# A change to a kernel

A Trainium2 kernel in Tile for eight cores. Each change is traced through the code before it is run; then its result is given, and at the end why.

## The inputs

From the reference program:

~~~python
D_MODEL = 1024
BATCH = 1
SEQ = 1024
DEPTH = 1
N_MIXERS = 4
EPS = 1e-6
POOL_WINDOWS = (2, 4, 8, 16)
POOL_GROUP = D_MODEL // len(POOL_WINDOWS)
S5_GROUP = 16
S5_GROUPS = D_MODEL // S5_GROUP
S5_STATE = 64
S5_DT_MIN = 1e-3
S5_DT_MAX = 1e-1
LRU_WIDTH = D_MODEL
LRU_BLOCKS = 4
LRU_BLOCK = LRU_WIDTH // LRU_BLOCKS
LRU_CONV = 4
LRU_C = 8.0
SB_HEADS = 16
SB_HEAD_DIM = D_MODEL // SB_HEADS
SB_Q_BLOCK = 128
FFN_HIDDEN = 2816
FFN_CONV = 3
kernel_name = "interleaved_pool_s5_rglru_stickbreak_trunk"
~~~

The reference program's inputs, by name, type and shape, before any split over the cores:

~~~text
x: bfloat16 [1, 1024, 1024]
norm_mix_g: bfloat16 [1, 1024]
norm_ffn_g: bfloat16 [1, 1024]
pool_w: bfloat16 [1, 4, 256, 256]
pool_b: bfloat16 [1, 1024]
pool_scale: bfloat16 [1, 1024]
s5_lam_re: bfloat16 [0, 64, 64]
s5_lam_im: bfloat16 [0, 64, 64]
s5_log_dt: bfloat16 [0, 64]
s5_b_re: bfloat16 [0, 64, 64, 16]
s5_b_im: bfloat16 [0, 64, 64, 16]
s5_c_re: bfloat16 [0, 64, 16, 64]
s5_c_im: bfloat16 [0, 64, 16, 64]
s5_d: bfloat16 [0, 1024]
s5_w_out: bfloat16 [0, 1024, 2048]
s5_b_out: bfloat16 [0, 2048]
lru_w_in: bfloat16 [0, 1024, 2048]
lru_conv_w: bfloat16 [0, 4, 1024]
lru_conv_b: bfloat16 [0, 1024]
lru_w_a: bfloat16 [0, 4, 256, 256]
lru_b_a: bfloat16 [0, 1024]
lru_w_x: bfloat16 [0, 4, 256, 256]
lru_b_x: bfloat16 [0, 1024]
lru_lam: bfloat16 [0, 1024]
lru_w_out: bfloat16 [0, 1024, 1024]
sb_w_qkv: bfloat16 [0, 1024, 3072]
sb_q_g: bfloat16 [0, 64]
sb_k_g: bfloat16 [0, 64]
sb_w_o: bfloat16 [0, 1024, 1024]
ffn_w_in: bfloat16 [1, 1024, 5632]
ffn_conv_w: bfloat16 [1, 3, 5632]
ffn_conv_b: bfloat16 [1, 5632]
ffn_w_out: bfloat16 [1, 2816, 1024]
~~~

## The kernel

This version passes the check below.

~~~python
import numpy as np
import ml_dtypes
import concourse.bass as bass
from concourse import mybir
from concourse.libnrt import (
    PhysicalAddress,
    get_dma_mask_from_physical,
    logical_to_physical_core_id,
)
BF = mybir.dt.bfloat16
F32 = mybir.dt.float32
ALU = mybir.AluOpType
AF = mybir.ActivationFunctionType
WINDOWS = (2, 4, 8, 16)
EPS = 1e-6
P = 128
D = 1024
T = 256
TH = T + 2
HALO = 17
BW = 143
KT = D // P
NH = 1408
NJ = NH // P
HID = 2816
NODE = 128
NWARM = 34
NPOST = 2
def input_shard_spec():
    return {}
def _band(first):
    b = np.zeros((P, 4, BW), np.float32)
    for gi, w in enumerate(WINDOWS):
        for t in range(BW):
            cnt = min(w, t + 1) if first else w
            for s in range(max(0, t - w + 1), min(t, P - 1) + 1):
                b[s, gi, t] += 1.0 / cnt
            if t < P:
                b[t, gi, t] -= 1.0
    return b
def _halo():
    b = np.zeros((P, 4, HALO), np.float32)
    for gi, w in enumerate(WINDOWS):
        for i in range(HALO):
            s = i - HALO
            for j in range(HALO):
                t = j - 2
                if t - w + 1 <= s <= t:
                    b[i, gi, j] += 1.0 / w
                if s == t:
                    b[i, gi, j] -= 1.0
    return b
CB = 2 * BW
CK = CB
CH = CK + 2 * 15
CI = CH + 2 * HALO
CS = CI + P
CW = CS + 2
CM = CW + 4 * NJ
CCOLS = CM + 2
def _table():
    inner, first, halo = _band(False), _band(True), _halo()
    tab = np.zeros((2, 2, P, CCOLS), np.float32)
    for v, band in enumerate((first, inner)):
        for h in range(2):
            t, gs = tab[v, h], slice(2 * h, 2 * h + 2)
            t[:, :CB] = band[:, gs].reshape(P, CB)
            t[:, CK:CH] = inner[:, gs, :15].reshape(P, 30)
            if v:
                t[:, CH:CI] = halo[:, gs].reshape(P, 2 * HALO)
                t[HALO - 2, CS] = t[HALO - 1, CS + 1] = 1.0
            else:
                t[:, CM:] = -1.0
            t[:, CI:CS] = np.eye(P)
            for k in range(2):
                for s in range(2):
                    for j in range(NJ):
                        t[44 * k + 22 * s + NJ * h + j, CW + (2 * k + s) * NJ + j] = 1.0
    return tab.reshape(4 * P, CCOLS).astype(ml_dtypes.bfloat16)
def kernel(tc, ins, outs):
    nc = tc.nc
    ET = mybir.EngineType
    x = ins["x"][0]
    out = outs[0][0]
    w_in = ins["ffn_w_in"][0]
    w_out = ins["ffn_w_out"][0]
    conv_w = ins["ffn_conv_w"][0]
    conv_b = ins["ffn_conv_b"][0]
    tab_d = nc.inline_tensor(_table(), name="pool_bands")
    with (
        tc.sbuf_pool(name="const", bufs=1) as cp,
        tc.sbuf_pool(name="work", bufs=4) as wp,
        tc.psum_pool(name="ps", bufs=6) as pp,
        tc.psum_pool(name="pso", bufs=2) as po,
    ):
        xt = [[cp.tile([P, 512], BF, name=f"x{t}_{o}") for o in range(2)] for t in range(2)]
        xh = cp.tile([P, 512], BF, name="xh")
        nc.vector.memset(xh[:], 0.0)
        xq = cp.tile([4 * HALO, 256], BF, name="xq")
        tab = cp.tile([P, CCOLS], BF, name="tab")
        pw = cp.tile([P, 4, 256], BF, name="pw")
        pscb = cp.tile([P, 512], BF, name="pscb")
        vec = cp.tile([16, P], BF, name="vec")
        cw = [cp.tile([8 * NJ, P], BF, name=f"cw{i}") for i in range(2)]
        chunks = [(0, 2), (2, 4), (4, 6), (6, 8), (8, 11)]
        wit = {
            (s, a, o): cp.tile([P, 4, (b - a) * P], BF, name=f"wi{s}_{a}_{o}") for a, b in chunks for s in range(2) for o in range(2)}
        wi = {}
        for a, b in chunks:
            for s in range(2):
                for j in range(a, b):
                    for k in range(KT):
                        wi[s, j, k] = wit[s, a, k // 4][:, k % 4, (j - a) * P : (j - a + 1) * P]
        wo = [cp.tile([P, NJ, 512], BF, name=f"wo{o}") for o in range(2)]
        pieces = [(0, 0, 256), (0, 256, 512), (1, 0, 256), (1, 256, 384), (1, 384, 512)]
        npc = len(pieces)
        gtile = [cp.tile([P, 8, 256], BF, name=f"gath{i}") for i in range(4)]
        gath = [g[:] for g in gtile[:3]] + [gtile[3][:, :, i * P : (i + 1) * P] for i in range(2)]
        hid = cp.tile([P, NJ, T], BF, name="hid")
        hidp = cp.tile([P, NJ, T], BF, name="hidp")
        dT = [cp.tile([P, 2, TH], BF, name=f"dT{i}") for i in range(2)]
        pwf = [cp.tile([P, 2, 256], BF, name=f"pwf{i}") for i in range(2)]
        x1g = [cp.tile([P, 2, TH], BF, name=f"x1g{i}") for i in range(4)]
        sqs = [cp.tile([P, TH], BF, name=f"sqs{i}") for i in range(2)]
        ones = cp.tile([P, P], BF, name="ones")
        epst = cp.tile([P, 1], F32, name="epst")
        def load_wi(arm, a, b, o, s):
            half = arm.logical % 2
            r0, c0 = (half ^ o) * 512, s * HID + half * NH
            nc.sync.dma_start(
                out=wit[s, a, o][:], in_=w_in[r0 : r0 + 512, c0 + a * P : c0 + b * P].rearrange("(k p) f -> p k f", p=P))
        nc.scalar.preload_act_table_set("abs_reciprocal_sqrt_and_small")
        for arm in tc.SwitchCoreId([ET.SP], n=NODE):
            r = arm.logical % 8
            t0, half = r // 2 * T, r % 2
            v0 = (2 * (t0 > 0) + half) * P
            h0 = t0 - HALO if t0 else 0
            q = nc.sync
            cols = [slice((half ^ o) * 512, (half ^ o) * 512 + 512) for o in range(2)]
            with tc.manual_schedule(engines={ET.SP}):
                for t in range(2):
                    for o in range(2):
                        q.dma_start(out=xt[t][o][:], in_=x[t0 + t * P : t0 + (t + 1) * P, cols[o]])
                q.dma_start(out=tab[:], in_=tab_d[v0 : v0 + P, :])
                q.dma_start(out=xh[0:32, :], in_=x[h0 : h0 + 32, cols[0]])
                q.dma_start(out=pscb[:], in_=ins["pool_scale"][0:1, cols[0]].broadcast_to([P, 512]))
                q.dma_start(out=pw[:], in_=ins["pool_w"][0, 2 * half : 2 * half + 2].rearrange("g (k p) d -> p (g k) d", p=P))
                for o in range(2):
                    for s in range(2):
                        load_wi(arm, 0, 2, o, s)
                taps_d = conv_w.rearrange("k (t p) -> (k t) p", p=P)
                q.dma_start(out=cw[0][:], in_=taps_d[0 : 8 * NJ, :])
                q.dma_start(out=cw[1][: 4 * NJ, :], in_=taps_d[8 * NJ :, :])
                q.dma_start(out=cw[1][4 * NJ :, :], in_=conv_b.rearrange("(t p) -> t p", p=P))
                load_wi(arm, 2, 4, 0, 0)
        with tc.manual_schedule(engines={ET.Pool}):
            for arm in tc.SwitchCoreId([ET.Pool], n=NODE):
                c0 = arm.logical % 2 * 512
                h0 = max(arm.logical % 8 // 2 * T - HALO, 0)
                q = nc.gpsimd
                q.dma_start(out=xq[:], in_=x[h0 : h0 + HALO, :].rearrange("s (q f) -> (s q) f", q=4))
                for i, nm in enumerate(("norm_mix_g", "norm_ffn_g", "pool_scale", "pool_b")):
                    q.dma_start(out=vec[4 * i : 4 * i + 4, :], in_=ins[nm][0, c0 : c0 + 512].rearrange("(k p) -> k p", p=P))
        nc.vector.memset(ones[:], 1.0 / D)
        nc.vector.memset(epst[:], EPS)
        hchunks = [(0, 8), (8, 10), (10, 11)]
        nh = len(hchunks)
        with tc.collective(
            replica_groups=[list(range(8))],
            shared_outs=[hidp[:], x1g[2][:], x1g[3][:], sqs[1][:]] + [g[:] for g in gtile],
            sems=nh + npc + 1 + 3,
        ) as cc, tc.manual_schedule(engines={ET.PE, ET.Activation, ET.DVE, ET.Pool}):
            ident = tab[:, CI:CS]
            def pair():
                return [pp.tile([P, 512], F32, name="ps")[:, 0:TH] for _ in range(2)]
            def to_partner(items):
                for arm in tc.SwitchCoreId([ET.Pool], n=NODE):
                    ph = arm.pa.phys
                    pa = PhysicalAddress.from_phys(ph ^ 1)
                    for dst, src, sem in items:
                        cc.remote_dma(
                            dst, src, remote_sem=sem, pid=pa.pnc, routing_id=pa.rid,
                            dma_engine_mask=get_dma_mask_from_physical(ph, ph ^ 1))
            wps = pp.tile([P, 512], F32, name="ps")
            def warm(n):
                for i in range(n):
                    nc.tensor.matmul(wps[:, 0:P], ones[:], ones[:], start=True, stop=True)
            ssd = cp.tile([P, 3], F32, name="ssd")
            ssa = cp.tile([P, 3], F32, name="ssa")
            sst = cp.tile([P, 3], F32, name="sst")
            rr = cp.tile([P, 3], F32, name="rr")
            nc.vector.memset(ssd[:], 0.0)
            nc.vector.memset(ssa[:], 0.0)
            b1 = cp.tile([P, 2, BW], BF, name="b1")
            b2 = cp.tile([P, 2, P], BF, name="b2")
            b0 = cp.tile([P, 2, HALO], BF, name="b0")
            nc.vector.memset(b0[:], 0.0)
            band = tab[:, 0:CB].rearrange("p (g t) -> p g t", g=2)
            def ssq_a(c, n, xa):
                sqa = wp.tile([P, 512], BF, name="sqa")
                nc.scalar.activation(sqa[:n], xa, AF.Square, accum_out=ssa[:n, c : c + 1])
            def ssq_d(c, n, xd):
                sqd = wp.tile([P, 512], BF, name="sqd")
                nc.vector.scalar_tensor_tensor(
                    out=sqd[:n], in0=xd, scalar=1.0, in1=xd, op0=ALU.mult, op1=ALU.mult, accum_out=ssd[:n, c : c + 1])
            ssq = cp.tile([4 * HALO, 1], F32, name="ssq")
            selq = cp.tile([4 * HALO, HALO], F32, name="selq")
            sqq = wp.tile([P, 256], BF, name="sqq")
            nc.gpsimd.memset(selq[:], 1.0)
            nc.gpsimd.affine_select(
                out=selq[:], in_=selq[:], pattern=[[-4, HALO]], compare_op=ALU.is_ge, fill=0.0, base=0, channel_multiplier=1)
            nc.gpsimd.affine_select(
                out=selq[:], in_=selq[:], pattern=[[4, HALO]], compare_op=ALU.is_ge, fill=0.0, base=3, channel_multiplier=-1)
            ssq_a(0, P, xt[0][0][:])
            nc.scalar.activation(sqq[: 4 * HALO], xq[:], AF.Square, accum_out=ssq[:])
            ssq_d(0, P, xt[0][1][:])
            nc.gpsimd.tensor_add(sst[:, 0:1], ssd[:, 0:1], ssa[:, 0:1])
            warm(NWARM - 7)
            psq = wps[:HALO, 256:257]
            nc.tensor.matmul(psq, selq[:], ssq[:], start=True, stop=True, skip_group_check=True)
            warm(7)
            ssq_a(2, P, xt[1][0][:])
            ssq_d(2, P, xt[1][1][:])
            nc.vector.tensor_add(sst[:, 2:3], ssd[:, 2:3], ssa[:, 2:3])
            nc.scalar.activation(rr[:, 0:1], sst[:, 0:1], AF.Abs_reciprocal_sqrt, bias=epst[:], scale=1.0 / D)
            nc.scalar.activation(rr[:HALO, 1:2], psq, AF.Abs_reciprocal_sqrt, bias=epst[:HALO], scale=1.0 / D)
            nc.scalar.activation(rr[:, 2:3], sst[:, 2:3], AF.Abs_reciprocal_sqrt, bias=epst[:], scale=1.0 / D)
            nc.scalar.activation(
                b2[:, :, 0:15], tab[:, CK:CH].rearrange("p (g t) -> p g t", g=2), AF.Copy, scale=rr[:, 2:3])
            nc.vector.tensor_scalar(out=b1[:].rearrange("p g t -> p (g t)"), in0=tab[:, 0:CB], scalar1=rr[:, 0:1], scalar2=None, op0=ALU.mult)
            nc.vector.tensor_scalar(out=b2[:, :, 15:], in0=band[:, :, 15:P], scalar1=rr[:, 2:3], scalar2=None, op0=ALU.mult)
            nc.gpsimd.tensor_scalar(
                out=b0[:HALO].rearrange("p g t -> p (g t)"), in0=tab[:HALO, CH:CI], scalar1=rr[:HALO, 1:2], scalar2=None, op0=ALU.mult)
            sq = [cp.tile([P, 2, TH], BF, name=f"sq{i}") for i in range(2)]
            sqp = [cp.tile([P, TH], BF, name=f"sqp{i}") for i in range(2)]
            h2T = [cp.tile([P, 2, TH], BF, name=f"h2T{i}") for i in range(4)]
            vecT = cp.tile([P, 16], F32, name="vecT")
            gmix, gffn = vecT[:, 0:4], vecT[:, 4:8]
            bbh = cp.tile([P, 4], BF, name="bbh")
            bb = cp.tile([P, 4], F32, name="bb")
            bg = cp.tile([P, 4], F32, name="bg")
            bneg = cp.tile([P, 4, 2], BF, name="bneg")
            def cs(c):
                return slice(c * P, (c + 1) * P)
            def pool_a(gi):
                v = pair()
                for k in range(2):
                    nc.tensor.matmul(v[k][:, 2:145], xt[0][0][:, cs(2 * gi + k)], b1[:, gi, :], start=True, stop=False, skip_group_check=True)
                for k in range(2):
                    nc.tensor.matmul(v[k][:, 0:17], xh[:, cs(2 * gi + k)], b0[:, gi, :], start=False, stop=False, skip_group_check=True)
                return v
            def pool_b(gi, v):
                for k in range(2):
                    nc.tensor.matmul(v[k][:, 130:258], xt[1][0][:, cs(2 * gi + k)], b2[:, gi, :], start=False, stop=True, skip_group_check=True)
            def proj_id(gi, v, o):
                nc.tensor.matmul(v[o][:, 2:130], xt[0][0][:, cs(2 * gi + o)], ident, start=True, stop=False, skip_group_check=True)
                nc.tensor.matmul(v[o][:, 130:258], xt[1][0][:, cs(2 * gi + o)], ident, start=False, stop=False, skip_group_check=True)
            def proj_sel(gi, v, o):
                nc.tensor.matmul(v[o][:, 0:2], xh[:, cs(2 * gi + o)], tab[:, CS:CW], start=False, stop=False, skip_group_check=True)
            def proj_neg(gi, v, o):
                nc.tensor.matmul(v[o][:, 0:2], ident, bneg[:, 2 * gi + o, :], start=False, stop=False, skip_group_check=True)
            def proj_b(gi, v):
                for o in range(2):
                    for k in range(2):
                        nc.tensor.matmul(v[o], pwf[gi][:, k, cs(o)], dT[gi][:, k, :], start=False, stop=(k == 1), skip_group_check=True)
                for k in range(2):
                    c = 2 * gi + k
                    if gi or not k:
                        nc.vector.tensor_scalar(
                            out=x1g[gi][:, k, :], in0=v[k], scalar1=bb[:, c : c + 1], scalar2=gffn[:, c : c + 1], op0=ALU.add, op1=ALU.mult)
                    else:
                        nc.scalar.activation(x1g[gi][:, k, :], v[k], AF.Identity, scale=gffn[:, c : c + 1], bias=bg[:, c : c + 1])
                for k in range(2):
                    c = 2 * gi + k
                    nc.scalar.activation(sq[gi][:, k, :], v[k], AF.Square, bias=bb[:, c : c + 1])
            def fold(gi, ks, eng):
                eng.tensor_mul(
                    pwf[gi][:, ks], pw[:, 2 * gi + ks.start : 2 * gi + ks.stop, :],
                    pscb[:, gi * 256 : (gi + 1) * 256].unsqueeze(1).broadcast_to([P, ks.stop - ks.start, 256]))
            def evac_d(gi, k, v, eng):
                g = gmix[:, 2 * gi + k : 2 * gi + k + 1]
                if eng is nc.vector:
                    eng.tensor_mul(dT[gi][:, k, :], v[k], g.broadcast_to([P, TH]))
                else:
                    eng.activation(dT[gi][:, k, :], v[k], AF.Identity, scale=g)
            pv = po.tile([P, 512], F32, name="pso")
            p0 = pair()
            p1 = [po.tile([P, 512], F32, name="pso")[:, 0:TH] for _ in range(2)]
            proj_id(0, p0, 0)
            proj_id(0, p0, 1)
            v0 = pool_a(0)
            nc.tensor.matmul(pv[:, 0:16], vec[:, :], ident[:16, :16], start=True, stop=True)
            nc.scalar.copy(vecT[:], pv[:, 0:16])
            nc.gpsimd.tensor_mul(bbh[:], vecT[:, 8:12], vecT[:, 12:16])
            nc.gpsimd.tensor_copy(bb[:], bbh[:])
            nc.gpsimd.tensor_mul(bneg[:], bbh[:].unsqueeze(2).broadcast_to([P, 4, 2]), tab[:, CM:].unsqueeze(1).broadcast_to([P, 4, 2]))
            nc.gpsimd.tensor_mul(bg[:], bb[:], gffn)
            pool_b(0, v0)
            v1 = pool_a(1)
            pool_b(1, v1)
            for gi, p in enumerate((p0, p1)):
                if gi:
                    proj_id(1, p, 0)
                    proj_id(1, p, 1)
                for o in range(2):
                    proj_sel(gi, p, o)
            for gi, p in enumerate((p0, p1)):
                for o in range(2):
                    proj_neg(gi, p, o)
            evac_d(0, 0, v0, nc.vector)
            evac_d(0, 1, v0, nc.scalar)
            fold(0, slice(0, 2), nc.vector)
            fold(1, slice(0, 1), nc.gpsimd)
            evac_d(1, 0, v1, nc.vector)
            evac_d(1, 1, v1, nc.scalar)
            fold(1, slice(1, 2), nc.vector)
            proj_b(0, p0)
            proj_b(1, p1)
            nc.vector.tensor_add(sqp[0][:], sq[0][:, 0, :], sq[0][:, 1, :])
            nc.vector.tensor_add(sqp[1][:], sqp[0][:], sq[1][:, 0, :])
            nc.vector.tensor_copy(wit[1, 2, 0][0:1, 0, 0:1], x1g[1][0:1, 0, 0:1])
            nc.vector.tensor_add(sqs[0][:], sqp[1][:], sq[1][:, 1, :])
            x1T = cp.tile([P, 4, TH], BF, name="x1T")
            for k in range(4):
                nc.scalar.activation(x1T[:, k, :], (p0 + p1)[k], AF.Identity, bias=bb[:, k : k + 1])
            nc.vector.tensor_copy(wit[0, 2, 1][0:1, 0, 0:1], sqs[0][0:1, 0:1])
            def ffn_mm(v, s, j, src, ks=range(KT)):
                for k in ks:
                    nc.tensor.matmul(v[s], wi[s, j, k], src[k // 2][:, k % 2, :], start=(k == 0), stop=(k == KT - 1))
            pss = pp.tile([P, 512], F32, name="ps")
            def stat(i):
                nc.tensor.matmul(pss[:, 0:TH], ones[:], sqs[i][:], start=(i == 0), stop=(i == 1))
            vj = [pair() for _ in range(NPOST)]
            for k in range(3):
                for s in range(2):
                    ffn_mm(vj[0], s, 0, x1g, range(k, k + 1))
            ffn_mm(vj[1], 0, 1, x1g, range(3))
            for s in range(2):
                ffn_mm(vj[0], s, 0, x1g, range(3, 4))
            ffn_mm(vj[1], 0, 1, x1g, range(3, 4))
            ffn_mm(vj[1], 1, 1, x1g, range(4))
            stat(0)
            for arm in tc.SwitchCoreId([ET.SP], n=NODE):
                half = arm.logical % 2
                with tc.manual_schedule(engines={ET.SP}):
                    load_wi(arm, 2, 4, 0, 1)
                    for a, b in chunks[1:]:
                        for o in range(a == 2, 2):
                            for s in range(2):
                                load_wi(arm, a, b, o, s)
                    for o in range(2):
                        k0, c0 = (half ^ o) * NH, half * 512
                        nc.sync.dma_start(out=wo[o][:], in_=w_out[k0 : k0 + NH, c0 : c0 + 512].rearrange("(k p) f -> p k f", p=P))
            xs = cc.sems[nh + npc + 1 :]
            to_partner([(x1g[2][:], x1g[0][:], xs[0]), (x1g[3][:], x1g[1][:], xs[1]), (sqs[1][:], sqs[0][:], xs[2])])
            cc.wait_inc(xs[0], 16, acquire=[x1g[2][:]])
            cc.wait_inc(xs[1], 16, acquire=[x1g[3][:]])
            cc.wait_inc(xs[2], 16, acquire=[sqs[1][:]])
            for k in (4, 6):
                for j in range(NPOST):
                    for s in range(2):
                        ffn_mm(vj[j], s, j, x1g, range(k, k + 2))
                        if (k, j, s) == (4, 0, 1):
                            stat(1)
            psc2 = po.tile([P, 512], F32, name="pso")
            cwT = cp.tile([P, 4, 2, NJ], F32, name="cwT")
            for i in range(2):
                nc.tensor.matmul(
                    psc2[:, 44 * i : 44 * i + 44], cw[i][:], tab[: 8 * NJ, CW:CM], start=(i == 0), stop=(i == 1), skip_group_check=True)
            rstb = cp.tile([P, TH], BF, name="rstb")
            nc.scalar.activation(rstb[:], pss[:, 0:TH], AF.Abs_reciprocal_sqrt, bias=epst[:])
            nc.scalar.preload_act_table_set("silu_and_others")
            rb2 = rstb[:].unsqueeze(1).broadcast_to([P, 2, TH])
            zt = [wp.tile([P, 2, TH], BF, name="zt") for _ in range(NPOST)]
            def post(j, s):
                nc.vector.tensor_mul(zt[j][:, s, :], vj[j][s], rstb[:])
            for gi in range(2):
                for k in range(2):
                    nc.vector.tensor_mul(h2T[gi][:, k, :], x1g[gi][:, k, :], rstb[:])
            nc.vector.tensor_mul(h2T[2][:], x1g[2][:], rb2)
            nc.vector.tensor_copy(cwT[:].rearrange("p k s j -> p (k s j)"), psc2[:, 0 : 8 * NJ])
            post(0, 0)
            nc.vector.tensor_mul(h2T[3][:], x1g[3][:], rb2)
            post(0, 1)
            for j in range(1, NPOST):
                post(j, 0)
                post(j, 1)
            def taps(z, s, j):
                w = [cwT[:, i, s, j : j + 1] for i in range(4)]
                return [z[:, i : i + T] for i in range(3)], w, [wp.tile([P, T], BF, name=f"c{i}{s}") for i in range(3)]
            def stt(o, z, w, add):
                nc.vector.scalar_tensor_tensor(out=o[:], in0=z, scalar=w, in1=add[:], op0=ALU.mult, op1=ALU.add)
            def silu(p):
                sg = wp.tile([P, T], BF, name="sg")
                nc.scalar.activation(sg[:], p[1][:], AF.Silu)
                return sg
            def gate(p, sg):
                nc.vector.tensor_mul(hid[:, p[0], :], sg[:], p[2][:])
            prev = None
            for j in range(NJ):
                if j >= NPOST:
                    v = pair()
                    if j == NPOST:
                        for k in range(0, KT, 2):
                            for s in range(2):
                                ffn_mm(v, s, j, h2T, range(k, k + 2))
                    else:
                        for s in range(2):
                            ffn_mm(v, s, j, h2T)
                    z = v
                else:
                    z = [zt[j][:, 0, :], zt[j][:, 1, :]]
                zv, wv, cv = taps(z[0], 0, j)
                zg, wg, cg = taps(z[1], 1, j)
                nc.scalar.activation(cv[2][:], zv[2], AF.Identity, bias=wv[3], scale=wv[2])
                nc.scalar.activation(cv[1][:], zv[1], AF.Identity, scale=wv[1])
                hv = wp.tile([P, T], BF, name="hv")
                hg = wp.tile([P, T], BF, name="hg")
                last = j == NJ - 1
                if last:
                    sg = silu(prev)
                nc.scalar.activation(cg[2][:], zg[2], AF.Identity, bias=wg[3], scale=wg[2])
                if prev and not last:
                    sg = silu(prev)
                stt(cv[0], zv[0], wv[0], cv[2])
                if last:
                    gate(prev, sg)
                    nc.vector.tensor_add(hv[:], cv[0][:], cv[1][:])
                stt(cg[1], zg[1], wg[1], cg[2])
                if not last:
                    nc.vector.tensor_add(hv[:], cv[0][:], cv[1][:])
                stt(hg, zg[0], wg[0], cg[1])
                if prev and not last:
                    gate(prev, sg)
                prev = (j, hg, hv)
            gate(prev, silu(prev))
            to_partner([(hidp[:, a:b, :], hid[:, a:b, :], cc.sems[i]) for i, (a, b) in enumerate(hchunks)])
            for i, (a, b) in enumerate(hchunks):
                cc.wait_inc(cc.sems[i], 16, acquire=[hidp[:, a:b, :]])
            out_ps = []
            def resid(i):
                t, c0, c1 = pieces[i]
                for k in range(c0 // P, c1 // P):
                    nc.tensor.matmul(
                        out_ps[i][:, k * P - c0 : (k + 1) * P - c0], x1T[:, k, 2 + t * P : 2 + (t + 1) * P], ident,
                        start=(t > 0 and k == c0 // P), stop=False, skip_group_check=True)
            def mul(i, o, k0, k1):
                t, c0, c1 = pieces[i]
                src = hidp if o else hid
                for k in range(k0, k1):
                    nc.tensor.matmul(
                        out_ps[i], src[:, k, t * P : (t + 1) * P], wo[o][:, k, c0:c1],
                        start=(t == 0 and o == 0 and k == 0), stop=(o == 1 and k == NJ - 1), skip_group_check=True)
            for t, c0, c1 in pieces:
                out_ps.append(pp.tile([P, 512], F32, name="ps")[:, 0 : c1 - c0])
            for i in range(2):
                mul(i, 0, 0, 10)
            for i in range(npc):
                resid(i)
            for i in range(2):
                mul(i, 0, 10, 11)
            for i in range(2):
                mul(i, 1, 0, 11)
            for i in range(2, npc):
                mul(i, 0, 0, 11)
                mul(i, 1, 0, 11)
            for i in range(npc):
                nc.scalar.copy(gath[i][:, 0, :], out_ps[i])
            gsem = cc.sems[nh : nh + npc + 1]
            for arm in tc.SwitchCoreId([ET.Pool, ET.SP], n=2 * NODE):
                lg, ph = arm.logical, arm.pa.phys
                r = lg % 8
                def phys(q):
                    return logical_to_physical_core_id(lg - r + q, arm.node_id_4, trn_type="TRN2")
                def store(t, c0, g, r0, r1):
                    for h in range(2):
                        nc.sync.dma_start(
                            out=out.rearrange("(g t p) (h f) -> t h p g f", g=4, t=2, h=2)[t, h][:, r0 // 2 : r1 // 2, c0 : c0 + 256],
                            in_=g.rearrange("p (g h) f -> h p g f", h=2)[h][:, r0 // 2 : r1 // 2, :])
                def wait(sem, g, r0, r1):
                    n = sum(get_dma_mask_from_physical(phys(q), ph).bit_count() for q in range(r0, r1))
                    cc.wait_inc(sem, n, acquire=[g[:, r0:r1, :]])
                if r:
                    pa = PhysicalAddress.from_phys(phys(0))
                    for i in range(npc):
                        late = i == npc - 1 and r > 3
                        cc.remote_dma(
                            gath[i][:, r, :], gath[i][:, 0, :], remote_sem=gsem[i + late], pid=pa.pnc, routing_id=pa.rid,
                            dma_engine_mask=get_dma_mask_from_physical(ph, phys(0)))
                else:
                    for i in range(3):
                        wait(gsem[i], gath[i], 1, 8)
                        store(pieces[i][0], pieces[i][1], gath[i], 0, 8)
                    wait(gsem[3], gath[3], 1, 8)
                    wait(gsem[4], gath[4], 1, 4)
                    store(1, 256, gtile[3][:], 0, 4)
                    wait(gsem[5], gath[4], 4, 8)
                    store(1, 256, gtile[3][:], 4, 8)
~~~

## The check

Each version is built for the chip and then run in the instruction-level simulator with its race detector on. The run must end, and the outputs must be finite and agree with the reference within bounds. A version can fail by a data race, a semaphore race, a deadlock, NaN or inf, wrong values, a read of memory that it has not written, or a refusal by the build. The simulator fills memory that was never written with NaN and refuses most reads of bytes that still belong to an earlier tile. Tile gives a tile its slot at its first write; tiles of one tag take their slots in the order in which the code first writes them, while other ready work may be reordered; a deadlock over slots is found when the kernel is built. The race detector takes semaphore waits and drains, with what follows from them, as order. Queue order serves between TensorE's matmuls and transposes, except in the row-tile case below; on another engine it does not order a compute instruction's write after an earlier compute instruction's read, whatever the distance. It also counts as data races, when nothing orders them, two engines on one PSUM bank and 32-partition quadrant, reads included; two matmuls from different row tiles of one tiling mode into one bank and quadrant; and two Pool instructions in which different Q7 cores both read or both write the same 16 partitions, the cores being counted from each operand's start partition. A wait on an engine's compute instruction covers its earlier compute instructions. Most reads of SBUF or PSUM bytes last written under another tensor's name are refused, padding included.

## Change 1, to the kernel above

~~~diff
--- before.py
+++ after.py
@@ -57,7 +57,8 @@
 CS = CI + P
 CW = CS + 2
 CM = CW + 4 * NJ
-CCOLS = CM + 2
+CQ = CM + 2
+CCOLS = CQ + HALO + 1
 def _table():
     inner, first, halo = _band(False), _band(True), _halo()
     tab = np.zeros((2, 2, P, CCOLS), np.float32)
@@ -69,9 +70,10 @@
             if v:
                 t[:, CH:CI] = halo[:, gs].reshape(P, 2 * HALO)
                 t[HALO - 2, CS] = t[HALO - 1, CS + 1] = 1.0
-            else:
-                t[:, CM:] = -1.0
+                t[:, CM:CQ] = 1.0
             t[:, CI:CS] = np.eye(P)
+            for i in range(HALO):
+                t[4 * i : 4 * i + 4, CQ + i] = 1.0
             for k in range(2):
                 for s in range(2):
                     for j in range(NJ):
@@ -206,30 +208,25 @@
             ssq = cp.tile([4 * HALO, 1], F32, name="ssq")
             selq = cp.tile([4 * HALO, HALO], F32, name="selq")
             sqq = wp.tile([P, 256], BF, name="sqq")
-            nc.gpsimd.memset(selq[:], 1.0)
-            nc.gpsimd.affine_select(
-                out=selq[:], in_=selq[:], pattern=[[-4, HALO]], compare_op=ALU.is_ge, fill=0.0, base=0, channel_multiplier=1)
-            nc.gpsimd.affine_select(
-                out=selq[:], in_=selq[:], pattern=[[4, HALO]], compare_op=ALU.is_ge, fill=0.0, base=3, channel_multiplier=-1)
             ssq_a(0, P, xt[0][0][:])
             nc.scalar.activation(sqq[: 4 * HALO], xq[:], AF.Square, accum_out=ssq[:])
             ssq_d(0, P, xt[0][1][:])
             nc.gpsimd.tensor_add(sst[:, 0:1], ssd[:, 0:1], ssa[:, 0:1])
-            warm(NWARM - 7)
+            warm(NWARM)
+            ssq_a(2, P, xt[1][0][:])
+            ssq_d(2, P, xt[1][1][:])
+            nc.scalar.copy(selq[:], tab[: 4 * HALO, CQ : CQ + HALO])
             psq = wps[:HALO, 256:257]
             nc.tensor.matmul(psq, selq[:], ssq[:], start=True, stop=True, skip_group_check=True)
-            warm(7)
-            ssq_a(2, P, xt[1][0][:])
-            ssq_d(2, P, xt[1][1][:])
-            nc.vector.tensor_add(sst[:, 2:3], ssd[:, 2:3], ssa[:, 2:3])
+            nc.gpsimd.tensor_scalar(out=sst[:, 2:3], in0=ssa[:, 2:3], scalar1=1.0 / D, scalar2=EPS, op0=ALU.mult, op1=ALU.add)
             nc.scalar.activation(rr[:, 0:1], sst[:, 0:1], AF.Abs_reciprocal_sqrt, bias=epst[:], scale=1.0 / D)
+            nc.scalar.activation(rr[:, 2:3], ssd[:, 2:3], AF.Abs_reciprocal_sqrt, bias=sst[:, 2:3], scale=1.0 / D)
             nc.scalar.activation(rr[:HALO, 1:2], psq, AF.Abs_reciprocal_sqrt, bias=epst[:HALO], scale=1.0 / D)
-            nc.scalar.activation(rr[:, 2:3], sst[:, 2:3], AF.Abs_reciprocal_sqrt, bias=epst[:], scale=1.0 / D)
             nc.scalar.activation(
                 b2[:, :, 0:15], tab[:, CK:CH].rearrange("p (g t) -> p g t", g=2), AF.Copy, scale=rr[:, 2:3])
             nc.vector.tensor_scalar(out=b1[:].rearrange("p g t -> p (g t)"), in0=tab[:, 0:CB], scalar1=rr[:, 0:1], scalar2=None, op0=ALU.mult)
             nc.vector.tensor_scalar(out=b2[:, :, 15:], in0=band[:, :, 15:P], scalar1=rr[:, 2:3], scalar2=None, op0=ALU.mult)
-            nc.gpsimd.tensor_scalar(
+            nc.vector.tensor_scalar(
                 out=b0[:HALO].rearrange("p g t -> p (g t)"), in0=tab[:HALO, CH:CI], scalar1=rr[:HALO, 1:2], scalar2=None, op0=ALU.mult)
             sq = [cp.tile([P, 2, TH], BF, name=f"sq{i}") for i in range(2)]
             sqp = [cp.tile([P, TH], BF, name=f"sqp{i}") for i in range(2)]
@@ -237,18 +234,15 @@
             vecT = cp.tile([P, 16], F32, name="vecT")
             gmix, gffn = vecT[:, 0:4], vecT[:, 4:8]
             bbh = cp.tile([P, 4], BF, name="bbh")
-            bb = cp.tile([P, 4], F32, name="bb")
-            bg = cp.tile([P, 4], F32, name="bg")
-            bneg = cp.tile([P, 4, 2], BF, name="bneg")
+            bbe = cp.tile([P, 4, 2], BF, name="bbe")
             def cs(c):
                 return slice(c * P, (c + 1) * P)
-            def pool_a(gi):
-                v = pair()
+            def pool_a(gi, v):
                 for k in range(2):
                     nc.tensor.matmul(v[k][:, 2:145], xt[0][0][:, cs(2 * gi + k)], b1[:, gi, :], start=True, stop=False, skip_group_check=True)
+            def pool_h(gi, v):
                 for k in range(2):
                     nc.tensor.matmul(v[k][:, 0:17], xh[:, cs(2 * gi + k)], b0[:, gi, :], start=False, stop=False, skip_group_check=True)
-                return v
             def pool_b(gi, v):
                 for k in range(2):
                     nc.tensor.matmul(v[k][:, 130:258], xt[1][0][:, cs(2 * gi + k)], b2[:, gi, :], start=False, stop=True, skip_group_check=True)
@@ -257,22 +251,22 @@
                 nc.tensor.matmul(v[o][:, 130:258], xt[1][0][:, cs(2 * gi + o)], ident, start=False, stop=False, skip_group_check=True)
             def proj_sel(gi, v, o):
                 nc.tensor.matmul(v[o][:, 0:2], xh[:, cs(2 * gi + o)], tab[:, CS:CW], start=False, stop=False, skip_group_check=True)
-            def proj_neg(gi, v, o):
-                nc.tensor.matmul(v[o][:, 0:2], ident, bneg[:, 2 * gi + o, :], start=False, stop=False, skip_group_check=True)
+            def proj_bias(gi, v, o):
+                c = 2 * gi + o
+                nc.tensor.matmul(v[o][:, 0:2], ident, bbe[:, c, :], start=False, stop=False, skip_group_check=True)
+                nc.tensor.matmul(v[o][:, 2:TH], ident, bbh[:, c : c + 1].broadcast_to([P, T]), start=False, stop=False, skip_group_check=True)
             def proj_b(gi, v):
                 for o in range(2):
                     for k in range(2):
                         nc.tensor.matmul(v[o], pwf[gi][:, k, cs(o)], dT[gi][:, k, :], start=False, stop=(k == 1), skip_group_check=True)
                 for k in range(2):
-                    c = 2 * gi + k
+                    g = gffn[:, 2 * gi + k : 2 * gi + k + 1]
                     if gi or not k:
-                        nc.vector.tensor_scalar(
-                            out=x1g[gi][:, k, :], in0=v[k], scalar1=bb[:, c : c + 1], scalar2=gffn[:, c : c + 1], op0=ALU.add, op1=ALU.mult)
+                        nc.vector.tensor_mul(x1g[gi][:, k, :], v[k], g.broadcast_to([P, TH]))
                     else:
-                        nc.scalar.activation(x1g[gi][:, k, :], v[k], AF.Identity, scale=gffn[:, c : c + 1], bias=bg[:, c : c + 1])
-                for k in range(2):
-                    c = 2 * gi + k
-                    nc.scalar.activation(sq[gi][:, k, :], v[k], AF.Square, bias=bb[:, c : c + 1])
+                        nc.scalar.activation(x1g[gi][:, k, :], v[k], AF.Identity, scale=g)
+                for k in range(2):
+                    nc.scalar.activation(sq[gi][:, k, :], v[k], AF.Square)
             def fold(gi, ks, eng):
                 eng.tensor_mul(
                     pwf[gi][:, ks], pw[:, 2 * gi + ks.start : 2 * gi + ks.stop, :],
@@ -284,19 +278,22 @@
                 else:
                     eng.activation(dT[gi][:, k, :], v[k], AF.Identity, scale=g)
             pv = po.tile([P, 512], F32, name="pso")
+            v0 = pair()
+            v1a = pp.tile([P, 512], F32, name="ps")[:, 0:TH]
             p0 = pair()
+            v1 = [v1a, pp.tile([P, 512], F32, name="ps")[:, 0:TH]]
             p1 = [po.tile([P, 512], F32, name="pso")[:, 0:TH] for _ in range(2)]
             proj_id(0, p0, 0)
             proj_id(0, p0, 1)
-            v0 = pool_a(0)
+            pool_a(0, v0)
             nc.tensor.matmul(pv[:, 0:16], vec[:, :], ident[:16, :16], start=True, stop=True)
             nc.scalar.copy(vecT[:], pv[:, 0:16])
             nc.gpsimd.tensor_mul(bbh[:], vecT[:, 8:12], vecT[:, 12:16])
-            nc.gpsimd.tensor_copy(bb[:], bbh[:])
-            nc.gpsimd.tensor_mul(bneg[:], bbh[:].unsqueeze(2).broadcast_to([P, 4, 2]), tab[:, CM:].unsqueeze(1).broadcast_to([P, 4, 2]))
-            nc.gpsimd.tensor_mul(bg[:], bb[:], gffn)
+            nc.gpsimd.tensor_mul(bbe[:], bbh[:].unsqueeze(2).broadcast_to([P, 4, 2]), tab[:, CM:CQ].unsqueeze(1).broadcast_to([P, 4, 2]))
+            pool_h(0, v0)
             pool_b(0, v0)
-            v1 = pool_a(1)
+            pool_a(1, v1)
+            pool_h(1, v1)
             pool_b(1, v1)
             for gi, p in enumerate((p0, p1)):
                 if gi:
@@ -306,7 +303,7 @@
                     proj_sel(gi, p, o)
             for gi, p in enumerate((p0, p1)):
                 for o in range(2):
-                    proj_neg(gi, p, o)
+                    proj_bias(gi, p, o)
             evac_d(0, 0, v0, nc.vector)
             evac_d(0, 1, v0, nc.scalar)
             fold(0, slice(0, 2), nc.vector)
@@ -322,22 +319,21 @@
             nc.vector.tensor_add(sqs[0][:], sqp[1][:], sq[1][:, 1, :])
             x1T = cp.tile([P, 4, TH], BF, name="x1T")
             for k in range(4):
-                nc.scalar.activation(x1T[:, k, :], (p0 + p1)[k], AF.Identity, bias=bb[:, k : k + 1])
+                nc.scalar.copy(x1T[:, k, :], (p0 + p1)[k])
             nc.vector.tensor_copy(wit[0, 2, 1][0:1, 0, 0:1], sqs[0][0:1, 0:1])
             def ffn_mm(v, s, j, src, ks=range(KT)):
                 for k in ks:
                     nc.tensor.matmul(v[s], wi[s, j, k], src[k // 2][:, k % 2, :], start=(k == 0), stop=(k == KT - 1))
-            pss = pp.tile([P, 512], F32, name="ps")
             def stat(i):
                 nc.tensor.matmul(pss[:, 0:TH], ones[:], sqs[i][:], start=(i == 0), stop=(i == 1))
             vj = [pair() for _ in range(NPOST)]
-            for k in range(3):
-                for s in range(2):
-                    ffn_mm(vj[0], s, 0, x1g, range(k, k + 1))
-            ffn_mm(vj[1], 0, 1, x1g, range(3))
+            pss = pp.tile([P, 512], F32, name="ps")
             for s in range(2):
-                ffn_mm(vj[0], s, 0, x1g, range(3, 4))
-            ffn_mm(vj[1], 0, 1, x1g, range(3, 4))
+                for j in range(2 - s):
+                    ffn_mm(vj[j], s, j, x1g, range(2))
+            for s in range(2):
+                for j in range(2 - s):
+                    ffn_mm(vj[j], s, j, x1g, range(2, 4))
             ffn_mm(vj[1], 1, 1, x1g, range(4))
             stat(0)
             for arm in tc.SwitchCoreId([ET.SP], n=NODE):
~~~

### Trace

1. The diff, hunk by hunk.
 - Table: `CQ = CM + 2` and `CCOLS = CQ + HALO + 1` widen `tab`. Columns `CM:CQ` become 1.0 for `v` = 1 instead of -1.0 for `v` = 0. Columns from `CQ` hold a 0/1 selector.
 - Statistics: the Pool construction of `selq` goes and ScalarE copies it from `tab`. `psq` moves after all 34 `warm` matmuls. `sst[:, 2:3]` and `rr[:, 2:3]` are formed differently, and `b0` moves from Pool to VectorE.
 - Names: `bb`, `bg`, `bneg` go and `bbe` comes. `pool_a` takes `v` and is split into `pool_a` and `pool_h`.
 - `proj_neg` becomes `proj_bias`, and `proj_b` drops its bias operands.
 - PSUM tag `ps`: the `tile()` calls for `v0`, `v1`, `p0`, `pss` are reordered.
 - `x1T` becomes a plain copy, and the first FFN matmuls are regrouped.

2. Table numbers. CB=286, CH=316, CI=350, CS=478, CW=480, CM=524, CQ=526, CCOLS=544. The selector spans 526..542 and column 543 stays zero. `tab` grows by 36 bytes per partition. `dma_start(out=tab[:], in_=tab_d[v0 : v0 + P, :])` fills all 544 columns, so every new column is written under the name `tab` before any read.

3. Does the selector equal the one removed? The two `affine_select` calls kept p - 4j >= 0 and 3 + 4j - p >= 0, that is p in 4j..4j+3. The table writes rows `4 * i : 4 * i + 4` of column `CQ + i`: i=0 rows 0..3, i=8 rows 32..35, i=16 rows 64..67. The tile has 68 rows and 17 columns, and `xq` puts token s, quarter q at partition 4s+q. The selector is equal, and the copy writes all 68 × 17 elements.

4. Order around `psq`. ScalarE runs `ssq_a(0)`, the `sqq` square writing `ssq`, `ssq_a(2)`, the `selq` copy, then `rr`. PE runs 34 warms, then `psq`. The matmul's operands both come from earlier ScalarE work that needs nothing from PE. `rr[:HALO, 1:2]` then waits on `psq`. No later matmul writes the `wps` tile, so the read is not exposed to a bank collision with another write to that tile. Tile makes the waits.

5. Is the new variance right? `sst` column 2 is ssa/1024 + EPS, and the activation computes rsqrt(ssd/1024 + that). The Trainium skill's ScalarE page gives func(scale*in + bias), with the bias allowed per partition. The sum equals the earlier one. Pool touches SBUF only. Column 1 of `sst` is never read. Column 0 keeps the old route.

6. `b0` on VectorE. The memset of all 128 rows precedes it on the same engine, and the new write covers rows 0..16 only, so rows 17..127 stay zero against `xh`. A write after a write is a dependency Tile tracks. Its wait for `rr` column 1 sits behind `b1` and `b2` on the queue. Could this stall form a cycle? `rr` column 1 needs `psq`, which needs nothing of `b0`, `b1` or `b2`. PE meets `pool_a(0)` needing `b1`, then `pv`, then `pool_h(0)` needing `b0`. Every arrow points backwards, so there is no cycle.

7. Slots of `ps`, six of them. First writes go: `wps` 0, `p0` 1 and 2 (by `proj_id`), `v0` 3 and 4, `v1a` 5, and the second `v1` tile is the seventh, which waits for `wps`. The last reader of `wps` is `rr[:HALO, 1:2]`, whose inputs precede `pool_a(1, v1)` on PE. It can be released. In `pso`, `pv` and `p1[0]` take both slots, and `p1[1]` waits for the `vecT` copy, whose matmul was issued earlier.

8. Later slots. First writes: `vj[0][0]`, `vj[1][0]`, `vj[0][1]`, `vj[1][1]`, then `pss` at `stat(0)`. `v0` and `v1` free four slots after the `evac_d` reads. `pss` needs a `p0` tile, free after its `x1T` copy; that ScalarE copy follows `proj_b`, which lies earlier on PE. No instruction between them needs the stalled `stat(0)`.

9. Accumulation bits in `p0`. `proj_id` with `start=True` on 2:130 clears the bank's bits and sets 128 columns; 130:258 and then 0:2 by `proj_sel` find clear bits and overwrite. `proj_bias` then adds to 0:2 and to 2:258, 2 + 256 columns = TH, and `proj_b` adds on top. The Trainium skill's PSUM page states exactly this add-or-overwrite rule. For `v0`, `pool_a` sets 2:145, `pool_h` overwrites 0:2 and adds 2:17, and `pool_b` adds 130:145 and overwrites the rest. `pv` between them is another bank.

10. Bias values. Identity times `bbh[:, c : c + 1]` gives the channel's bias on its partition for every column. In columns 0:2 the old code had -b + b = 0 on a first-token core and b elsewhere; the new `bbe` is b×0 on the first and b×1 elsewhere, because `t[:, CM:CQ] = 1.0` sits under `if v:`. The old `bb` was `bbh` converted, so the rounding of the bias is the same. The repeated moving operand has a zero element step along the free dimension, expressible as the step/count pairs of the SBUF page, with partitions still in dim 0. Its 256 columns fit one bank.

11. Are `bb`, `bg` or `bneg` still used? `proj_b` now computes v*g, squares v without a bias, and `x1T` copies v; since v holds the bias, all three match the earlier formulas. No use remains. The VectorE multiply has one PSUM and one SBUF input, within the one-PSUM-input limit.

12. FFN regrouping. s=0 runs j=0 and 1, s=1 runs j=0, with k 0..1, then the same with k 2..3; `vj[1][1]` takes k 0..3. Each tile sees k=0 first with `start`, and k 4..7 come later with `stop` at 7. Each product appears once. `pss` is defined before `stat` is called.

13. Weighing. No new wait points forward, no byte is read before its named writer, and the sums agree. The riskiest new access is the zero-step moving operand `bbh[:, c : c + 1].broadcast_to([P, T])` accumulating on 2:TH. It closes on `proj_id` having set those columns' bits first, and on the Pool write of `bbh` that depends only on the earlier `pv` matmul. The small remaining doubt is a builder objection to that operand. The forecast is a pass.

Verdict before the run: it passes the check (chance of passing: 88 in 100).

### Result

The version passed the check.

## Why change 1 passed

A near version read memory that it had not written, or went out of bounds:

~~~text
concourse.bass_interp.WorkerFailure: Worker process crashed during simulation: 1 (exit code 1), 2 (exit code 1), 3 (exit code 1), 4 (exit code 1), 5 (exit code 1), 6 (exit code 1), 7 (exit code 1), 8 (exit code 1)
Worker 1 raised RuntimeError: Attempt to read data for sbuf tensor selq_3256 (id: 66) accessed memory that's uninitialized
(The other workers' errors are in this exception's `raised`, and on stderr.)
~~~

From that version to this one:

~~~diff
--- before.py
+++ after.py
@@ -214,9 +214,9 @@
             nc.gpsimd.tensor_add(sst[:, 0:1], ssd[:, 0:1], ssa[:, 0:1])
             warm(NWARM)
-            psq = wps[:HALO, 256:257]
-            nc.tensor.matmul(psq, selq[:], ssq[:], start=True, stop=True, skip_group_check=True)
             ssq_a(2, P, xt[1][0][:])
             ssq_d(2, P, xt[1][1][:])
             nc.scalar.copy(selq[:], tab[: 4 * HALO, CQ : CQ + HALO])
+            psq = wps[:HALO, 256:257]
+            nc.tensor.matmul(psq, selq[:], ssq[:], start=True, stop=True, skip_group_check=True)
             nc.gpsimd.tensor_scalar(out=sst[:, 2:3], in0=ssa[:, 2:3], scalar1=1.0 / D, scalar2=EPS, op0=ALU.mult, op1=ALU.add)
             nc.scalar.activation(rr[:, 0:1], sst[:, 0:1], AF.Abs_reciprocal_sqrt, bias=epst[:], scale=1.0 / D)
~~~

The place where the near version broke is `selq`. The change removes its Pool writers, the `memset` and two `affine_select` calls, which stood ahead of the `psq` matmul in the passing kernel. One ScalarE line replaces them: `nc.scalar.copy(selq[:], tab[: 4 * HALO, CQ : CQ + HALO])`.

A read gets a wait only on a write traced before it, so the copy must stand above `nc.tensor.matmul(psq, selq[:], ssq[:], ...)`. It does here. It fills all 68 × 17 elements that the matmul reads, and the load of `tab` covers columns 526 to 542.

The near version issued the matmul directly after `warm(NWARM)`, above the copy. No write of `selq` preceded that read, so nothing made it wait. The message names that tensor: `selq_3256` "accessed memory that's uninitialized". The two versions differ only in where the `psq` lines stand.

The deciding rule is that the writer must precede the reader in the code; the message shows the breach. Moving `psq` down makes no cycle of waits: `selq` and `ssq` come from ScalarE work that needs nothing from PE. The pass is a simulator run; the chip is not run.

The trace in hindsight. The forecast was right. Step 4 decided it, with step 3: "The matmul's operands both come from earlier ScalarE work", and the copy writes every element of `selq`. The final step ranked the zero-step operand `bbh[:, c : c + 1].broadcast_to([P, T])` as riskiest, while the near version failed on `selq`, which step 4 had already closed. Recounted: `CQ` 526, `CCOLS` 544, 36 more bytes, six `ps` slots with the second `v1` tile seventh, and columns 0:2 plus 2:258 making `TH`. The pass settles the doubt about a builder objection to the broadcast operand and the slot orders of steps 7 and 8, in the build and simulator only.

To carry over. When a tile's writer is replaced by one on another engine, check that the new write stands above the tile's first read in the code, because a write placed below gives that read nothing to wait for, and that it covers every element read together with the tile's other earlier writes.
